# A change to a kernel

A Trainium2 kernel in Tile. Each change is traced through the code before it is run; then its result is given, and at the end why.

## The inputs

From the reference program:

~~~python
D_MODEL = 2048
BATCH = 1
SEQ = 256
DEPTH = 1
DEC_BATCH = 8
DEC_SEQ = 1
PAST_LEN = 2048
PAGE_SIZE = 128
D_MIX = D_MODEL
D_A = D_MIX // 2
D_B = D_MIX - D_A
H_A = 4
DK = D_A // H_A
DV = D_A // H_A
G_B = 8
CONV_W = 3
D_FF = 5504
CHUNK = 64
GATE_CAP = 15.0
EPS = 1e-6
D_IN_TOT = 4 * D_A + 2 * H_A + 3 * D_B
kernel_name = "hymba_mlstm_shortconv_macaron_step"
_drawn_inputs = setup_inputs
def setup_inputs(seed: int = 0) -> dict:
    key = jax.random.key(seed)
    ks = iter(jax.random.split(key, 32))
    f32 = jnp.float32
    def nrm(shape, scale):
        return jax.random.normal(next(ks), shape, f32) * scale
    def gain(shape):
        return 1.0 + nrm(shape, 0.05)
    b_in = jax.random.normal(next(ks), (DEPTH, H_A), f32) * 0.1
    b_fg = 3.0 + jax.random.normal(next(ks), (DEPTH, H_A), f32) * 0.1
    return {
        "x_prompt": nrm((BATCH, SEQ, D_MODEL), 1.0),
        "x_sample": nrm((DEC_BATCH, DEC_SEQ, D_MODEL), 1.0),
        "state_mlstm_C": nrm((DEPTH, DEC_BATCH, H_A, DK, DV), 0.1),
        "state_mlstm_n": nrm((DEPTH, DEC_BATCH, H_A, DK), 0.1),
        "state_mlstm_m": nrm((DEPTH, DEC_BATCH, H_A), 1.0),
        "state_conv": nrm((DEPTH, DEC_BATCH, CONV_W - 1, D_B), 1.0),
        "norm_ffn1": gain((DEPTH, D_MODEL)),
        "ffn1_gate": nrm((DEPTH, D_MODEL, D_FF), D_MODEL ** -0.5),
        "ffn1_up": nrm((DEPTH, D_MODEL, D_FF), D_MODEL ** -0.5),
        "ffn1_down": nrm((DEPTH, D_FF, D_MODEL), D_FF ** -0.5),
        "norm_mix": gain((DEPTH, D_MODEL)),
        "w_in": nrm((DEPTH, D_MODEL, D_IN_TOT), D_MODEL ** -0.5),
        "b_gates": jnp.concatenate([b_in, b_fg], axis=-1),
        "conv_w": nrm((DEPTH, CONV_W, D_B), CONV_W ** -0.5),
        "conv_b": nrm((DEPTH, D_B), 0.02),
        "norm_mlstm": gain((DEPTH, D_A)),
        "norm_conv": gain((DEPTH, D_B)),
        "w_out": nrm((DEPTH, D_MIX, D_MODEL), D_MIX ** -0.5),
        "norm_ffn2": gain((DEPTH, D_MODEL)),
        "ffn2_gate": nrm((DEPTH, D_MODEL, D_FF), D_MODEL ** -0.5),
        "ffn2_up": nrm((DEPTH, D_MODEL, D_FF), D_MODEL ** -0.5),
        "ffn2_down": nrm((DEPTH, D_FF, D_MODEL), D_FF ** -0.5),
        "norm_final": gain((D_MODEL,)),
    }
def setup_inputs(seed=0):
    import zlib
    import numpy as np
    out = dict(_drawn_inputs(seed))
    spreads = {}
    factors = {'conv_b': 4.82, 'norm_mlstm': 3.775, 'norm_ffn2': 3.65}
    for name, (base, spread) in spreads.items():
        noise = np.random.default_rng([zlib.crc32(name.encode()), seed]).standard_normal(out[name].shape)
        drawn = base * np.exp(spread * noise) if base else spread * noise
        out[name] = __import__('jax').numpy.asarray(drawn.astype(out[name].dtype))
    for name, factor in factors.items():
        out[name] = (out[name] * factor).astype(out[name].dtype)
    return out
~~~

## The kernel

This version passes the check below. Parts that the changes do not touch are left out, as marked.

~~~python
from contextlib import ExitStack
import concourse.bass as bass
import concourse.tile as tile
from concourse import mybir
from concourse.masks import make_identity
from concourse._compat import with_exitstack
F32 = mybir.dt.float32
F32R = mybir.dt.float32r
F16 = mybir.dt.float16
AF = mybir.ActivationFunctionType
ALU = mybir.AluOpType
D = 2048
KB = D // 128
SEQ = 256
NS = 8
T = SEQ + NS
DFF = 5504
NFB = DFF // 128
# ... lines 19 to 24 left out
WK = 8
WARM = 29
SW, SX, S3 = 2.0**14, 2.0**8, 2.0**8
SA = {"1": 2.0**9, "2": 2.0**7}
SEEN = 16
# ... lines 30 to 32 left out
SPANS = [slice(128, T), slice(0, 128)]
# ... lines 34 to 36 left out
SEVEN = list(range(7, 22, 3)) + list(range(22, NFB, 3))
TH = T // 2
# ... lines 39 to 47 left out
MIX_ORDER = "h0 c0 h1 c1 c2 h2 c3 c4 h3 c5 c6 c7 o0 o1 o2 o3 o4 o5 o6 o7".split()
# ... lines 49 to 51 left out
def weight_plan(a, apart=()):
    plan = []
    def add(key, src, n, m=128):
        parts = -(-n // WK)
        cut = [n * i // parts for i in range(parts + 1)]
        for k0, k1 in zip(cut, cut[1:]):
            plan.append((key, src[:, k0:k1, :], k1 - k0, m, 1))
    def ffn(layer, first):
        gu, d = a[f"w{layer}gu"], a[f"w{layer}d"]
        for half, blocks in enumerate(HALVES):
            for j in blocks:
                if j >= first and j not in apart:
                    add((layer, "g", j), gu[j, 0], KB)
                    add((layer, "u", j), gu[j, 1], KB)
            for db in range(KB):
                b0, b1 = blocks[0], blocks[-1] + 1
                add((layer, "d", half, db), d[db][:, b0:b1, :], b1 - b0)
    four = a["w1gu"][0:2].rearrange("j g p k m -> p (j g) k m")
    for k0, nk, j0, nj in FIRST:
        plan.append(("four", four[:, j0 : j0 + nj, k0 : k0 + nk, :], nj * nk, 128, nj))
    ffn("1", 2)
    add("gates", a["wg"], KB, 64)
    for item in MIX_ORDER:
        for b in mix_blocks(item):
            add(("in", b), a["win"][b], KB)
    half = KB // 2
    for k0 in (0, half):
        for db in range(2):
            add(("out", db), a["wout"][db][:, k0 : k0 + half], half)
    for db in range(2, KB):
        add(("out", db), a["wout"][db], KB)
    ffn("2", 0)
    return plan
def hymba_step(tc: tile.TileContext, a: dict):
    nc = tc.nc
    with tc.tile_pool(name="shared", bufs=1) as pool:
# ... lines 88 to 96 left out
        with tc.If(again == 0, preferred_fallthrough_block=False, label="held") as held:
            pass
        with held.Else():
            step(tc, a, shared)
@with_exitstack
def step(ctx: ExitStack, tc: tile.TileContext, a: dict, shared, bad=None):
# ... lines 103 to 105 left out
    half_size = bad is not None
    PART = F16 if half_size else F32R
    sw, sx, s3 = (SW, SX, S3) if half_size else (1.0, 1.0, 1.0)
    sa = SA if half_size else {"1": 1.0, "2": 1.0}
    AHEAD = 5 if half_size else 2
    queue = nc.gpsimd if half_size else nc.sync
    side = nc.gpsimd if half_size else nc.vector
    const = ctx.enter_context(tc.tile_pool(name="const", bufs=1))
    hpool = ctx.enter_context(tc.tile_pool(name="hpool", bufs=1))
    xpool = ctx.enter_context(tc.tile_pool(name="xpool", bufs=1))
    wpool = ctx.enter_context(tc.tile_pool(name="wpool", bufs=3))
    tmp = ctx.enter_context(tc.tile_pool(name="tmp", bufs=2))
    psum = ctx.enter_context(tc.tile_pool(name="psum", bufs=4, space=PSUM))
# ... lines 119 to 121 left out
    for kb in range(0, KB, 2):
        t = hpool.tile([128, 2, T], F32, name=f"h{kb}", tag=f"h{kb}")
        hpair.append(t)
        h += [t[:, 0, :], t[:, 1, :]]
    bg = const.tile([64, 1], F32, name="bg")
    queue.dma_start(bg, a["bg"])
# ... lines 128 to 130 left out
    if half_size:
# ... lines 132 to 138 left out
    if half_size:
        for _ in range(WARM):
            idle = psum.tile([128, 512], F32, tag="ps", name="idle", bufs=8)
# ... lines 142 to 145 left out
    for n, g in ((D, 1.0 / (sw * sx)), (D, 1.0), (HD, 1.0), (128, 1.0)):
# ... lines 147 to 150 left out
    if half_size:
        gains = const.tile([128, V_FIN], F32, name="gains")
    if half_size:
# ... lines 154 to 159 left out
    plan = weight_plan(a, SEVEN if half_size else ())
    ready = []
    def high(dst, src, scale=1.0):
        if half_size or not isinstance(scale, float):
            nc.scalar.activation(dst, src, AF.Copy, scale=scale)
        else:
            nc.scalar.copy(dst, src)
    def low(dst, src, hi, scale=1.0):
        hi = hi if half_size else hi.bitcast(F32)
        if half_size or not isinstance(scale, float):
            nc.vector.scalar_tensor_tensor(
                dst, src, scale, hi, op0=ALU.mult, op1=ALU.subtract
            )
        else:
            nc.vector.tensor_tensor(dst, src, hi, op=ALU.subtract)
    def fetch():
        if not plan:
            return
        key, src, n, m, several = plan.pop(0)
        raw = wpool.tile([128, WK, 128], F32, tag="wraw", name="wraw", bufs=AHEAD + 1)[:, :n, :m]
        dst = raw.rearrange("p (f k) m -> p f k m", f=several) if several > 1 else raw
        nc.sync.dma_start(dst, src)
        hi = wpool.tile([128, WK, 128], PART, tag="whi", name="whi", bufs=AHEAD + 1)
        lo = wpool.tile([128, WK, 128], PART, tag="wlo", name="wlo", bufs=AHEAD + 1)
# ... lines 184 to 195 stand in the diff
    def tick(step=None):
        if step is None:
            seq[0] = int(seq[0]) + 1
        else:
            seq[0] += step
        for fn, args in agenda.pop(seq[0], []):
            fn(*args)
    def bank():
        return psum.tile([128, 512], F32, tag="ps", name="ps", bufs=8)
    def three(ps, wh, wl, xk, first, last):
        nc.tensor.matmul(ps, wh, xk[:, 0, :], start=first, stop=False)
        nc.tensor.matmul(ps, wh, xk[:, 1, :], start=False, stop=False)
        nc.tensor.matmul(ps, wl, xk[:, 0, :], start=False, stop=last)
    def product(key, x, order, m=128):
        tick()
# ... lines 211 to 217 stand in the diff
            for i in range(n):
                three(
# ... lines 220 to 288 stand in the diff
            return lambda k: forms[k][:, :, n]
        work = (
            (p, 1, lambda k: x[k][:, :, left]), (p, 0, lambda k: x[k + 8][:, :, left]),
            (r, 0, form(3)),
        )
        if c == 1:
            work = (
                (q, 0, lambda k: x[k][:, :, right]), (q, 2, form(1)), (q, 1, form(0)),
                (p, 2, form(2)),
            )
        for f, (ps, col, b) in enumerate(work):
            out = ps[:, col * TH : (col + 1) * TH]
            for k in range(8):
                for term, (w, part) in enumerate(((hi, 0), (hi, 1), (lo, 0))):
                    nc.tensor.matmul(
                        out, w[:, f, k, :], b(k)[:, part, :], start=(k + term == 0),
                        stop=(k == 7 and term == 2),
                    )
            if f == 1:
                tick(0.5)
    def product_beside(key, x):
# ... lines 310 to 316 stand in the diff
            for k in range(0, n, 4):
                for term, (w, part) in enumerate(((hi, 0), (hi, 1), (lo, 0))):
                    for c in range(4):
                        nc.tensor.matmul(
                            ps[32 * c : 32 * c + 32], w[:, k + c, :32],
                            x[k0 + k + c][:, part, :], start=(k0 + k + term == 0),
                            stop=(k0 + k + 4 == KB and term == 2), tile_position=(0, 32 * c),
                        )
            if k0 + n < KB:
                fetch()
        return ps
    def products2(keys, x, order):
        ps = [bank()[:, :T] for _ in keys]
        k = 0
# ... lines 331 to 337 stand in the diff
                for i in range(n):
                    three(
                        ps[j], hi[:, i, :], lo[:, i, :], x[order[k + i]], k + i == 0,
                        k + i == len(order) - 1,
                    )
                fetch()
                if j == 0:
                    tick(0.5)
            k += n
        return ps
    def products_by_span(keys, x, order, spans):
        if len(spans) == 1:
            for key in keys:
                yield key, spans[0], product(key, x, order)
            return
        held = {key: [] for key in keys}
        for _ in range(len(ready) + len(plan)):
            if not ready:
                fetch()
            tile_ = ready.pop(0)
            held[tile_[0]].append(tile_)
            fetch()
        for cols in spans:
            for key in keys:
# ... lines 362 to 364 left out
                for n_, (_, hi, lo, n) in enumerate(held[key]):
                    for i in range(n):
                        three(
                            ps, hi[:, i, :], lo[:, i, :], x[order[k]][:, :, cols], k == 0,
                            k == len(order) - 1,
# ... lines 370 to 373 left out
                yield key, cols, ps
    def products4(x, ahead):
        ps = [bank()[:, :T] for _ in range(4)]
        ahead(FIRST[0])
        fetch()
        for g, (k0, nk, j0, nj) in enumerate(FIRST):
# ... lines 380 to 382 left out
            else:
                while len(ready) < AHEAD + 1:
                    fetch()
            _, hi, lo, _ = ready.pop(0)
            for n, (w, part) in enumerate(((hi, 0), (hi, 1), (lo, 0))):
# ... lines 388 to 394 left out
    def t264(tag, bufs=2, p=128):
        return tmp.tile([p, T], F32, tag=tag, name=tag, bufs=bufs)
    def split(dst, src, scale):
        high(dst[:, 0, :], src, scale)
        low(dst[:, 1, :], src, dst[:, 0, :], scale)
    stat = squares = None
    stats, norms, verdicts = [], [], []
    if half_size:
# ... lines 403 to 405 left out
        twins = const.tile([128, 2, 2 * len(SEVEN)], F32, name="twins")
        twin = iter(range(2 * len(SEVEN)))
    def watch(ps, rows=None):
        if half_size:
            j, n = len(stats), ps.shape[-1]
            stats.append(j)
            for r in rows or [slice(0, 128)]:
                nc.vector.tensor_reduce(
                    stat[r, j : j + 1], ps[r, n - SEEN : n], axis=mybir.AxisListType.X,
                    op=ALU.add, apply_absolute_value=True,
                )
    def watch_norm(ssum):
        if half_size:
            j = 2 * len(norms)
            norms.append(j)
            for i, op in enumerate((ALU.min, ALU.add)):
                nc.vector.tensor_reduce(
                    squares[:, j + i : j + i + 1], ssum, axis=mybir.AxisListType.X, op=op
                )
    def judge_pairs(pairs):
        one, other = pairs[:, 0], pairs[:, 1]
        n = one.shape[-1]
        ok = tmp.tile([128, 3, n], F32, tag="okp", name="okp", bufs=1)
# ... lines 429 to 440 left out
        nc.vector.tensor_reduce(all_ok, ok, axis=mybir.AxisListType.XY, op=ALU.min)
        verdicts.append(all_ok)
    def judge(x, bounds):
        n = x.shape[-1]
        ok = tmp.tile([128, NSTAT], F32, tag="ok", name="ok", bufs=1)[:, :n]
# ... lines 446 to 450 left out
        nc.vector.tensor_reduce(all_ok, ok, axis=mybir.AxisListType.X, op=ALU.min)
        verdicts.append(all_ok)
    def rsqrt(out, ssum, n, g=1.0, later=False):
        s = rs[n, g]
        w = ssum.shape[-1]
        narrow = w <= NS
        def part(tag):
            if narrow:
                return tmp.tile([128, NS], F32, tag=tag + "8", name=tag + "8", bufs=2)
            return t264(tag, 1)
        y = part("rs_y")
        nc.scalar.activation(
            y[:, :w], ssum, AF.Abs_reciprocal_sqrt, bias=eps[n, g], scale=1.0 / (n * s * s)
        )
        def newton():
# ... lines 466 to 469 left out
            nc.vector.scalar_tensor_tensor(
                q[:, :w], ssum, n * EPS, q[:, :w], op0=ALU.add, op1=ALU.mult
            )
            nc.vector.scalar_tensor_tensor(
                out, q[:, :w], 3.0 * n * s * s, y[:, :w], op0=ALU.add, op1=ALU.mult
# ... lines 475 to 478 left out
    def column_sums(*src):
        ps = bank()[:, : src[0].shape[-1]]
        for i, s in enumerate(src):
            nc.tensor.matmul(ps, ones, s, start=(i == 0), stop=(i == len(src) - 1))
        return ps
    class Norm:
        def __init__(self, tag, col):
            self.tag, self.col, self.x, self.acc = tag, col, [None] * KB, None
            self.forms = []
        def block(self, kb):
            self.cut(kb)
            self.square(kb)
        def cut(self, kb):
            x = xpool.tile([128, 2, T], PART, tag=f"x{kb}", name=f"x{self.tag}{kb}")
            gain = gains[:, self.col + kb : self.col + kb + 1]
            if half_size and self.col == V_N1 and kb == 0:
                nc.vector.tensor_scalar(
                    x[:, 0, :], h[0], vecs[:, self.col : self.col + 1], sx, op0=ALU.mult,
                    op1=ALU.mult,
                )
                nc.vector.tensor_scalar_mul(gains, vecs[:, :V_FIN], sx)
                low(x[:, 1, :], h[0], x[:, 0, :], gain)
            else:
                split(x, h[kb], gain)
# ... lines 503 to 522 stand in the diff
            side.tensor_tensor(sq, h[kb], h[kb], op=ALU.mult)
            if new:
                self.acc = sq
            else:
                side.tensor_tensor(self.acc, self.acc, sq, op=ALU.add)
        def square_pairs(self, pool, pairs):
            for i in pairs:
                sq = pool.tile([128, 2, T], F32, tag=f"f{i}", name=f"sq{i}")
                nc.scalar.activation(sq, hpair[i], AF.Square)
                if i == 0:
                    self.acc = sq
                else:
                    nc.vector.tensor_tensor(self.acc, self.acc, sq, op=ALU.add)
                if i == KB // 2 - 1:
                    acc = t264("acc", 1)
                    nc.vector.tensor_tensor(acc, self.acc[:, 0], self.acc[:, 1], op=ALU.add)
                    self.acc = acc
        def finish_span(self, cols, *rest):
            self.ssum = column_sums(self.acc[:, cols], *rest)
            newton = rsqrt(self.r[:, cols], self.ssum, D, later=True)
            if half_size:
                j = len(stats)
                stats.append(j)
                nc.scalar.activation(
                    t264("ta")[:, : cols.stop - cols.start], self.ssum, AF.Copy, scale=2.0**10,
# ... lines 548 to 550 left out
        def finish(self, *rest):
            self.r = t264("rstd", 1)
            self.ssum = column_sums(self.acc, *rest)
            rsqrt(self.r, self.ssum, D, 1.0 / (sw * sx))
            at(2, watch_norm, self.ssum)
    def ffn(layer, norm, done, start=None, end=None):
        with ExitStack() as stack:
            apool = stack.enter_context(tc.tile_pool(name=f"act_{norm.tag}", bufs=1))
            norm.fpool = fpool = stack.enter_context(
                tc.tile_pool(name=f"forms_{norm.tag}", bufs=1)
            )
            early = {}
            def gate_up(j, which):
                return early.pop((j, which), None) or product((layer, which, j), norm.x, range(KB))
            first = True
            seven = {}
# ... lines 567 to 601 stand in the diff
                        order += [("seven", i, j, 0)]
                    elif half_size and j - 2 in SEVEN:
                        order += [("seven", i - 2, j - 2, 1), ("one", i, j, 0)]
                    else:
                        order += [("one", i, j, 0)]
                for kind, i, j, c in order:
# ... lines 608 to 614 stand in the diff
                    if first and start is not None:
                        ps4 = start()
                        for n, ps in enumerate(ps4):
                            early[n // 2, "gu"[n % 2]] = ps
                        for step, pairs in ((0, (0, 1, 2)), (1, (3, 4)), (1.5, (5, 6)), (2, (7,))):
                            at(step, norm.square_pairs, fpool, pairs)
                        tick(0)
                        for which in "gu":
# ... lines 623 to 629 stand in the diff
                        first = False
                    zg = t264("ta")
                    nc.vector.tensor_tensor(zg, pg, norm.r, op=ALU.mult)
                    watch(pg)
                    sg = t264("tb")
                    nc.scalar.activation(sg, zg, AF.Silu)
                    pu = gate_up(j, "u")
                    zu = t264("tc")
                    nc.vector.tensor_tensor(zu, pu, norm.r, op=ALU.mult)
# ... lines 639 to 644 stand in the diff
                        h[db], ps, 0.5 / (sw * sa[layer]), h[db], op0=ALU.mult, op1=ALU.add
                    )
                    if half == 1:
                        done(db)
                    watch(ps)
                if apart:
                    keys = [(layer, "d", half, db) for db in range(KB - apart, KB)]
                    end(keys, act, list(blocks), 0.5 / (sw * sa[layer]))
    n1 = Norm("1", V_N1)
    def ahead(part):
        k0, n, j0, _ = part
        if j0 == 0:
            if k0:
                nc.sync.dma_start(
                    hpair[k0 // 2][:, k0 % 2 : k0 % 2 + n, :], a["xt"][:, k0 : k0 + n, :]
                )
            for kb in range(k0, k0 + n):
                n1.cut(kb)
# ... lines 663 to 668 stand in the diff
        bank=bank, at=at, tick=tick, queue=queue, side=side,
        beyond=beyond, half_size=half_size,
        watch=watch, high=high, low=low, PART=PART, s3=s3,
        out_scale=1.0 / (sw * s3),
    ))
    nf = Norm("f", V_FIN)
    spans = SPANS if half_size else [slice(0, T)]
    nf.r = t264("rstd", 1)
    def gained(kb, cols):
        gain = vecs[:, V_FIN + kb : V_FIN + kb + 1]
        nc.scalar.activation(h[kb][:, cols], h[kb][:, cols], AF.Copy, scale=gain)
    def done(kb):
        nf.square(kb)
        gained(kb, slice(0, T))
    def scaled(i, cols, dma):
        t = hpair[i][:, :, cols]
        r = nf.r[:, cols].unsqueeze(1).to_broadcast([128, 2, cols.stop - cols.start])
# ... lines 686 to 688 left out
    def end(keys, act, order, scale):
        sums, late = [], []
        def early_span(cols, sums):
            nf.finish_span(cols, *sums)()
# ... lines 693 to 695 left out
            late.append(cols)
        for key, cols, ps in products_by_span(keys, act, order, spans):
            db = key[-1]
            t = h[db][:, cols]
            nc.vector.scalar_tensor_tensor(t, ps, scale, t, op0=ALU.mult, op1=ALU.add)
            sq = t264("sq")[:, : cols.stop - cols.start]
            nc.vector.tensor_tensor(sq, t, t, op=ALU.mult)
            sums.append(sq)
            if cols is spans[0]:
# ... lines 705 to 707 left out
            elif cols is not spans[-1]:
                at(1.5, early_span, cols, sums)
                sums = []
        newton = nf.finish_span(cols, *sums)
# ... lines 712 to 717 left out
    def judge_early():
        early.append(len(stats))
        judge(stat[:, : early[0]], SUMS)
        judge(squares, SQUARES)
        judge(twins.rearrange("p g n -> p (g n)"), SUMS)
        judge_pairs(twins)
    def judge_late():
        late = stat[:, early[0] : len(stats)]
        n = len(stats) - early[0]
        ok = tmp.tile([128, 2, n], F32, tag="ok", name="ok", bufs=1)
# ... lines 728 to 737 left out
    if half_size:
# ... lines 739 to 743 left out
    if half_size:
# ... lines 745 to 748 left out
        tc.mark_branch_hint_location("held", "LikelyTaken", engines=BRANCHING)
        tc.no_sync_barrier()
    for i in range(1 + half_size, NP):
        scaled(i, cols, queues[i])
def mix(tc, a, nm, n2, h, e):
    nc = tc.nc
    const, tmp, psum, vecs, zeros, ones = (
        e["const"], e["tmp"], e["psum"], e["vecs"], e["zeros"], e["ones"])
    ident, bg = e["ident"], e["bg"]
    product, split, rsqrt, column_sums, t264 = (
        e["product"], e["split"], e["rsqrt"], e["column_sums"], e["t264"])
    bank, at, tick, queue, side = e["bank"], e["at"], e["tick"], e["queue"], e["side"]
    watch, high, low, PART = e["watch"], e["high"], e["low"], e["PART"]
    all_k = range(KB)
    def project(b, out=None, tag="ta"):
        ps = product(("in", b), nm.x, all_k)
        z = out if out is not None else t264(tag)
# ... lines 766 to 769 left out
    keep = outer.enter_context(tc.tile_pool(name="keep", bufs=1))
    x3 = [None] * 16
    for cb in range(8):
        x3[8 + cb] = keep.tile([128, 2, T], PART, tag=f"yb{cb}", name=f"yb{cb}")
    ha = [keep.tile([128, 2, T], F32, tag=f"ha{i}", name=f"ha{i}") for i in range(NH)]
    inner = ExitStack()
    mp = inner.enter_context(tc.tile_pool(name="mixp", bufs=1))
    def gates_scaled():
        nc.vector.tensor_tensor(zg, psg, nm.r[:64], op=ALU.mult)
        watch(psg, [slice(0, 4), slice(32, 36)])
    zg = t264("ta", p=64)
    if e["half_size"]:
        rows64 = mp.tile([128, 64], F32, name="rows64")
        nc.vector.memset(rows64, 0.0)
        for g in range(2):
            nc.vector.tensor_reduce(
                rows64[:, 32 * g : 32 * g + 16],
                ident.rearrange("p (c g r) -> p g r c", c=4, g=2)[:, g],
                axis=mybir.AxisListType.X, op=ALU.add,
            )
        beside = e["product_beside"]("gates", nm.x)
        parts = t264("tb")
        nc.scalar.copy(parts, beside)
        psg = bank()[:64, :T]
        def gates_add():
            nm.finish()
            nc.tensor.matmul(psg, rows64, parts, start=True, stop=True)
# ... lines 797 to 804 left out
    gl = mp.tile([64, T], F32, name="gl")
    la, lb, lc = (t264(tag, p=64) for tag in ("sq", "tc", "yc"))
    f = slice(32, 64)
# ... lines 808 to 817 left out
    queue.dma_start(m0, a["m0"])
    buf = mp.tile([128, 8, NS, 2], F32, name="buf")
    queue.dma_start(buf, a["conv0"])
    ua = mp.tile([128, 8, SEQ + 2 + 3 * NS], F32, name="ua")
    uas = ua[:, :, SEQ + 2 :].rearrange("p c (b j) -> p c b j", j=3)
    side.memset(ua[:, :, 0:2], 0.0)
    at(2, lambda: side.tensor_copy(uas[:, :, :, 0:2], buf))
# ... lines 825 to 835 left out
    def gates_series():
        for n in (13, 11, 9, 7, 5, 3):
            nc.vector.scalar_tensor_tensor(
                lc[f], lc[f], 1.0 / n, lb[f], op0=ALU.add, op1=ALU.mult
            )
    def gates_rows():
        nc.vector.scalar_tensor_tensor(lc[f], lc[f], 1.0, la[f], op0=ALU.add, op1=ALU.mult)
        nc.vector.tensor_scalar_min(lb[f], gl[f], 0.0)
        nc.vector.scalar_tensor_tensor(gl[f], lc[f], -2.0, lb[f], op0=ALU.mult, op1=ALU.add)
        nc.vector.tensor_copy(rows[:, 0, :], gl[32:36, :SEQ])
        nc.vector.tensor_tensor_scan(
            rows[:, 1, :], rows[:, 0, :], gl[0:4, :SEQ], 0.0, op0=ALU.add, op1=ALU.max
        )
        queue.dma_start(drows, rows)
        queue.dma_start(a["m_p"], rows[:, 1, SEQ - 1 : SEQ])
    def gates_by_token():
        pst = bank()
        for sb in range(2):
            nc.tensor.transpose(
                pst[:, 64 * sb : 64 * sb + 64], gl[:, 128 * sb : 128 * sb + 128], ident[:64, :64]
            )
        nc.tensor.transpose(pst[:8, 128:192], gl[:, SEQ:T], ident[:64, :64])
        for sb in range(2):
            nc.tensor.transpose(
                pst[:, 192 + 4 * sb : 196 + 4 * sb], rows[:, 1, 128 * sb : 128 * sb + 128],
# ... lines 861 to 870 left out
        nc.vector.tensor_tensor(mi, gs[:, 32:36], m0, op=ALU.add)
        nc.vector.tensor_tensor(ms, mi, gs[:, 0:4], op=ALU.max)
        nc.vector.tensor_tensor(si, mi, ms, op=ALU.subtract)
        nc.vector.tensor_tensor(wi, gs[:, 0:4], ms, op=ALU.subtract)
        nc.scalar.activation(sm[:, 2:4, :], sm[:, 2:4, :], AF.Exp)
        nc.scalar.activation(em, ms, AF.Exp, scale=-1.0)
        queue.dma_start(dsi, si)
        queue.dma_start(sib, dsi.partition_broadcast(128))
        queue.dma_start(a["m_s"], ms)
    for n, fn in (
        (2, gates_cap), (3, gates_log), (3, gates_series), (4, gates_rows), (5.5, gates_by_token)
    ):
        at(n, fn)
    class Head:
        def __init__(self, hd):
            self.hd = hd
            self.n = mp.tile([8, HD], F32, tag="n", name="n")
            queue.dma_start(self.n, a["n0"][:, hd])
# ... lines 889 to 897 left out
            for n, b in enumerate(head_blocks(hd)):
                t = mp.tile([128, T], F32, tag=f"qkv{n}", name="qkv", bufs=2)
                qkv.append(project(b, out=t))
# ... lines 901 to 926 left out
            at(13.5, self.norm)
            at(14.5, self.scale)
        def load_decays(self):
            self.bc = mp.tile([128, 2, SEQ], F32, tag="bc", name="bc", bufs=1)
            queue.dma_start(self.bc, drows[self.hd].partition_broadcast(128))
        def mask_log_f(self):
            self.ex = []
            for sb in range(2):
                w = SEQ - 128 * sb
                x = mp.tile([128, w], F32, tag=f"ex{sb}", name="ex", bufs=2)
                if e["half_size"]:
                    nc.gpsimd.affine_select(
                        x, self.bc[:, 0, 128 * sb :], pattern=[[1, w]], compare_op=ALU.is_gt,
                        fill=0.0, base=0, channel_multiplier=-1,
                    )
                else:
                    nc.vector.tensor_tensor(
                        x, self.bc[:, 0, 128 * sb :], e["beyond"][:, :w], op=ALU.mult
                    )
                self.ex.append(x)
        def decays(self):
            for sb, x in enumerate(self.ex):
                w = SEQ - 128 * sb
                nc.vector.tensor_tensor_scan(
                    x, x, zeros[:, :w], icol[:, sb, self.hd : self.hd + 1],
                    op0=ALU.add, op1=ALU.add,
                )
                nc.vector.tensor_tensor(x, x, self.bc[:, 1, 128 * sb :], op=ALU.subtract)
# ... lines 955 to 957 left out
        def mask_decays(self):
            for x in self.ex:
                if e["half_size"]:
# ... lines 961 to 968 left out
        def scores(self):
            self.ps = ps = bank()
            for sb in range(2):
                w = SEQ - 128 * sb
                for i in range(2):
                    nc.tensor.matmul(
                        ps[:, 256 * sb : 256 * sb + w],
                        self.k[i][:, 128 * sb : 128 * sb + 128], self.q[i][:, 128 * sb : SEQ],
                        start=(i == 0), stop=(i == 1),
                    )
        def weigh(self):
            self.p = []
            for sb in range(2):
                w = SEQ - 128 * sb
                t = mp.tile([128, w], F32, tag=f"p{sb}", name="p")
                nc.vector.scalar_tensor_tensor(
                    t, self.ps[:, 256 * sb : 256 * sb + w], 1.0 / 16.0, self.ex[sb],
                    op0=ALU.mult, op1=ALU.mult,
                )
                self.p.append(t)
        def by_token(self):
            self.pk, self.pv = pk, pv = bank(), bank()
            for sb in range(2):
                for i in range(2):
                    c = slice(256 * sb + 128 * i, 256 * sb + 128 * i + 128)
                    s = slice(128 * sb, 128 * sb + 128)
                    nc.tensor.transpose(pk[:, c], self.k[i][:, s], ident)
                    nc.tensor.transpose(pv[:, c], self.v[i][:, s], ident)
        def keys_values(self):
            pk, pv = self.pk, self.pv
            self.vt = vt = mp.tile([128, 2, HD + 1], F32, tag="vt", name="vt")
            side.memset(vt[:, :, HD : HD + 1], 1.0)
            self.kt = kt = mp.tile([128, 2, HD], F32, tag="kt", name="kt")
            for sb in range(2):
                w = SEQ - 128 * sb
                nc.vector.tensor_scalar(
                    kt[:, sb, :], pk[:, 256 * sb : 256 * sb + 256],
                    self.ex[sb][:, w - 1 : w], 1.0 / 16.0, op0=ALU.mult, op1=ALU.mult,
                )
            nc.scalar.copy(vt[:, :, :HD], pv.rearrange("p (s c) -> p s c", s=2))
        def outputs(self):
            self.po = [bank()[:, : HD + 1] for _ in range(2)]
            for tb, po in enumerate(self.po):
                for sb in range(tb + 1):
                    c = 128 * (tb - sb)
                    nc.tensor.matmul(
                        po, self.p[sb][:, c : c + 128], self.vt[:, sb, :],
                        start=(sb == 0), stop=(sb == tb),
                    )
        def size(self):
            self.den = mp.tile([128, 2], F32, tag="den", name="den", bufs=2)
            for tb, po in enumerate(self.po):
                nc.scalar.activation(self.den[:, tb : tb + 1], po[:, HD : HD + 1], AF.Abs)
# ... lines 1022 to 1024 left out
        def spread(self):
            self.ss = ss = mp.tile([128, 2], F32, tag="ss", name="ss", bufs=2)
            for tb, po in enumerate(self.po):
                junk = mp.tile([128, HD], F32, tag="jkh", name="jkh")
                nc.scalar.activation(
                    junk, po[:, :HD], AF.Square, scale=self.den[:, tb : tb + 1],
                    accum_out=ss[:, tb : tb + 1],
                )
        def root(self):
            self.rt = mp.tile([128, 2], F32, tag="rt", name="rt", bufs=2)
            self.newton_t = rsqrt(self.rt, self.ss, HD, later=True)
        def normed(self):
# ... lines 1037 to 1039 left out
            for tb, po in enumerate(self.po):
                nc.scalar.activation(
                    ht[:, tb, :], po[:, :HD], AF.Copy, scale=self.rt[:, tb : tb + 1]
                )
        def by_channel(self):
            self.pt = pt = bank()
            for eb in range(2):
                for tb in range(2):
                    nc.tensor.transpose(
                        pt[:, 256 * eb + 128 * tb : 256 * eb + 128 * tb + 128],
                        self.ht[:, tb, 128 * eb : 128 * eb + 128], ident,
# ... lines 1051 to 1055 left out
        def state(self):
            self.pc = []
            for db in range(2):
                pc = bank()
                self.pc.append(pc)
                for sb in range(2):
                    nc.tensor.matmul(
                        pc[:, : HD + 1], self.kt[:, sb, 128 * db : 128 * db + 128],
                        self.vt[:, sb, :], start=(sb == 0), stop=(sb == 1),
                    )
        def keep_state(self):
# ... lines 1067 to 1069 left out
            queue.dma_start(a["c_p"][:, self.hd], co)
        def samples(self):
            self.pq = pq = bank()
            for i in range(2):
                nc.tensor.transpose(
                    pq[:8, 128 * i : 128 * i + 128], self.q[i][:, SEQ:T], ident
# ... lines 1076 to 1149 left out
        def norm(self):
            self.rs = mp.tile([128, NS], F32, tag="rs8", name="rs8")
            sums = column_sums(self.sq[:, 0, :], self.sq[:, 1, :])
# ... lines 1153 to 1159 left out
    class Conv:
# ... lines 1161 to 1202 left out
        def sums(self):
# ... lines 1204 to 1211 left out
        def high(self):
            high(x3[8 + self.cb][:, 0, :], self.y, e["s3"])
        def low(self):
            t = x3[8 + self.cb]
            low(t[:, 1, :], self.y, t[:, 0, :], e["s3"])
    class Gate:
        def __init__(self, ob):
            self.ob = ob
            self.z = project(O + ob, tag="zo" if e["half_size"] else "ta")
            steps = (1, 1.5, 2, 2) if ob == last[-1] else (1.5, 2, 2.5, 3)
# ... lines 1222 to 1250 left out
    with tc.tile_pool(name="x3a", bufs=1, reuse_waits="tile") as x3p:
# ... lines 1252 to 1262 left out
        order = list(range(8, 16)) + list(range(8))
# ... lines 1264 to 1276 left out
def kernel(**inputs):
# ... lines 1278 to 1294 left out
    order = list(range(8, 16)) + list(range(8))
# ... lines 1296 to 1340 left out
~~~

## The check

Each version is built for the chip and then run in the instruction-level simulator with its race detector on. The run must end, and the outputs must be finite and agree with the reference within bounds. A version can fail by a data race, a semaphore race, a deadlock, NaN or inf, wrong values, a read of memory that it has not written, or a refusal by the build. The simulator fills memory that was never written with NaN and refuses most reads of bytes that still belong to an earlier tile. Tile gives a tile its slot at its first write; tiles of one tag take their slots in the order in which the code first writes them, while other ready work may be reordered; a deadlock over slots is found when the kernel is built. The race detector takes semaphore waits and drains, with what follows from them, as order. Queue order serves between TensorE's matmuls and transposes, except in the row-tile case below; on another engine it does not order a compute instruction's write after an earlier compute instruction's read, whatever the distance. It also counts as data races, when nothing orders them, two engines on one PSUM bank and 32-partition quadrant, reads included; two matmuls from different row tiles of one tiling mode into one bank and quadrant; and two Pool instructions in which different Q7 cores both read or both write the same 16 partitions, the cores being counted from each operand's start partition. A wait on an engine's compute instruction covers its earlier compute instructions. Most reads of SBUF or PSUM bytes last written under another tensor's name are refused, padding included.

## Change 1, to the kernel above

~~~diff
--- before.py
+++ after.py
@@ -184,12 +184,23 @@
         pairs = [(raw, (hi, lo), slice(0, m))]
         if half_size and key == "gates":
             pairs = [(raw[:, :, 32 * g :], (hi, lo), slice(16 * g, 16 * g + 16)) for g in (0, 1)]
+        lows = []
         for src, (h_, l_), cols in pairs:
             h_, l_ = h_[:, :n, cols], l_[:, :n, cols]
             src = src[:, :, : cols.stop - cols.start]
             high(h_, src, sw)
-            low(l_, src, h_, sw)
-        ready.append((key, hi, lo, n))
+            lows.append((l_, src, h_, sw))
+        release()
+        held.append((lows, (key, hi, lo, n)))
+        if not lag[0]:
+            release()
+    held, lag = [], [False]
+    def release():
+        for lows, tile_ in held:
+            for x in lows:
+                low(*x)
+            ready.append(tile_)
+        held.clear()
     seq, agenda = [0], {}
     def at(delta, fn, *args):
         agenda.setdefault(int(seq[0]) + delta, []).append((fn, args))
@@ -211,7 +222,7 @@
         ps = bank()[:m, :T]
         k, half = 0, 0.5
         while k < len(order):
-            while plan and len(ready) < AHEAD:
+            while plan and len(ready) + len(held) < AHEAD:
                 fetch()
             got, hi, lo, n = ready.pop(0)
             assert got == key, (got, key)
@@ -220,69 +231,70 @@
                     ps, hi[:, i, :m], lo[:, i, :m], x[order[k]], k == 0, k == len(order) - 1
                 )
                 k += 1
-            if k < len(order):
+            if k < len(order) or lag[0]:
                 fetch()
-            if pieces:
-                next(pieces[0], None)
+            prepare_step()
             tick(half)
             half = 0
         return ps
-    pieces, formed = [], ([], [])
+    steps, step_no, step_end, formed = {}, [None], [0], {}
     def prepare(pool, layer):
         gu = a[f"w{layer}gu"]
+        ks = [slice(0, 4), slice(4, 8)]
+        raws = [None, None]
+        steps.clear()
+        step_no[0] = None
         def load(j, c):
-            raw = pool.tile([128, 4, 4, 128], F32, tag="raw", name="sraw", bufs=2)
+            raws[c] = raw = pool.tile([128, 4, 4, 128], F32, tag="raw", name="sraw", bufs=2)
             for g in range(2):
                 blocks = gu[j, g].rearrange("p (s k) m -> p s k m", s=2)
-                nc.sync.dma_start(raw[:, 2 * g : 2 * g + 2], blocks[:, :, 4 * c : 4 * c + 4, :])
-            return raw
-        raws = [load(SEVEN[0], c) for c in range(2)]
+                queue.dma_start(raw[:, 2 * g : 2 * g + 2], blocks[:, :, ks[c], :])
+        def blocks(j, c):
+            if c == 0:
+                formed[j, 0] = [
+                    pool.tile([128, 3, 8, 128], PART, tag=f"sa{i}", name=f"sa{i}")
+                    for i in range(2)
+                ]
+            high(formed[j, 0][0][:, :, ks[c]], raws[c][:, 0:3], sw)
+        def blocks_low(j, c):
+            hi, lo = formed[j, 0]
+            low(lo[:, :, ks[c]], raws[c][:, 0:3], hi[:, :, ks[c]], sw)
+        sums = [None]
+        def all_sums(j, c):
+            raw = raws[c]
+            if c == 0:
+                formed[j, 1] = [
+                    pool.tile([128, 4, 8, 128], PART, tag=f"sb{i}", name=f"sb{i}")
+                    for i in range(2)
+                ]
+            sums[0] = s = pool.tile([128, 4, 4, 128], F32, tag="ssum", name="ssum")
+            nc.vector.tensor_tensor(s[:, 2], raw[:, 2], raw[:, 3], op=ALU.add)
+            nc.vector.tensor_tensor(s[:, 3], s[:, 2], raw[:, 1], op=ALU.subtract)
+            nc.vector.tensor_tensor(
+                s[:, 0:2], raw[:, 0:4:2],
+                s[:, 3].unsqueeze(1).to_broadcast([128, 2, 4, 128]), op=ALU.subtract,
+            )
+            high(formed[j, 1][0][:, :, ks[c]], s, sw)
+        def sums_low(j, c):
+            hi, lo = formed[j, 1]
+            low(lo[:, :, ks[c]], sums[0], hi[:, :, ks[c]], sw)
         for n, j in enumerate(SEVEN):
-            after = SEVEN[n + 1 : n + 2]
-            while formed[0]:
-                yield
-            ahi, alo = (
-                pool.tile([128, 3, 8, 128], PART, tag=f"sa{i}", name=f"sa{i}") for i in range(2)
-            )
+            for s, fn, c in (
+                (2, blocks, 0), (3, blocks_low, 0), (3, blocks, 1), (4, blocks_low, 1),
+                (5, all_sums, 0), (6, sums_low, 0), (7, all_sums, 1), (8, sums_low, 1),
+            ):
+                steps.setdefault(8 * n + s - (3 if n == 0 else 0), []).append((fn, j, c))
             for c in range(2):
-                k = slice(4 * c, 4 * c + 4)
-                high(ahi[:, :, k], raws[c][:, 0:3], sw)
-                low(alo[:, :, k], raws[c][:, 0:3], ahi[:, :, k], sw)
-                if c == 0:
-                    yield
-            formed[0].append((ahi, alo))
-            for c in range(2):
-                k = slice(4 * c, 4 * c + 4)
-                raw = raws[c]
-                sums = pool.tile([128, 4, 4, 128], F32, tag="ssum", name="ssum")
-                nc.vector.tensor_tensor(sums[:, 2], raw[:, 2], raw[:, 3], op=ALU.add)
-                nc.vector.tensor_tensor(sums[:, 3], sums[:, 2], raw[:, 1], op=ALU.subtract)
-                yield
-                while formed[1]:
-                    yield
-                if c == 0:
-                    bhi, blo = (
-                        pool.tile([128, 4, 8, 128], PART, tag=f"sb{i}", name=f"sb{i}")
-                        for i in range(2)
-                    )
-                nc.vector.tensor_tensor(
-                    sums[:, 0:2], raw[:, 0:4:2],
-                    sums[:, 3].unsqueeze(1).to_broadcast([128, 2, 4, 128]), op=ALU.subtract,
-                )
-                high(bhi[:, :, k], sums, sw)
-                yield
-                low(blo[:, :, k], sums, bhi[:, :, k], sw)
-                if after:
-                    raws[c] = load(after[0], c)
-                if c == 0:
-                    yield
-            formed[1].append((bhi, blo))
-            yield
-    def chunk_by_seven(c, x, forms, banks):
+                s = -4 if n == 0 else 8 * n + (-2, -1)[c]
+                steps.setdefault(s, []).append((load, j, c))
+    def prepare_step():
+        if step_no[0] is not None and step_no[0] < step_end[0]:
+            for fn, j, c in steps.get(step_no[0], ()):
+                fn(j, c)
+            step_no[0] += 1
+    def chunk_by_seven(j, c, x, forms, banks):
         tick()
-        while not formed[c]:
-            next(pieces[0])
-        hi, lo = formed[c].pop(0)
+        hi, lo = formed.pop((j, c))
         p, q, r = banks
         left, right = slice(0, TH), slice(TH, T)
         def form(n):
@@ -310,7 +322,7 @@
         tick()
         ps = bank()[:, :T]
         for k0 in range(0, KB, WK):
-            while plan and len(ready) < AHEAD:
+            while plan and len(ready) + len(held) < AHEAD:
                 fetch()
             got, hi, lo, n = ready.pop(0)
             assert got == key and n == WK, (got, key, n)
@@ -331,7 +343,7 @@
         while k < len(order):
             tick()
             for j, key in enumerate(keys):
-                while plan and len(ready) < AHEAD:
+                while plan and len(ready) + len(held) < AHEAD:
                     fetch()
                 got, hi, lo, n = ready.pop(0)
                 assert got == key, (got, key)
@@ -503,20 +515,23 @@
             self.x[kb] = x
             return x
         def form(self, k):
-            b = tmp.tile([128, 4, TH], F32, tag="form_b", name="form_b", bufs=1)
-            t = tmp.tile([128, 4, TH], F32, tag="form_t", name="form_t", bufs=1)
+            b = tmp.tile([128, 7, TH], F32, tag="y7", name="form_b", bufs=1)
+            t = tmp.tile([128, 4, TH], F32, tag="form_t", name="form_t", bufs=2)
             for i, kb in enumerate((k + 8, k)):
                 nc.scalar.activation(
                     b[:, 2 * i : 2 * i + 2].rearrange("p s t -> p (s t)"), h[kb], AF.Copy,
                     scale=gains[:, self.col + kb : self.col + kb + 1],
                 )
-            nc.vector.tensor_tensor(t[:, 0:2], b[:, 1:4:2], b[:, 0:2], op=ALU.subtract)
-            nc.vector.tensor_tensor(t[:, 2], b[:, 3], t[:, 0], op=ALU.subtract)
-            nc.vector.tensor_tensor(t[:, 3], t[:, 2], b[:, 2], op=ALU.subtract)
+            side.tensor_tensor(t[:, 0:2], b[:, 1:4:2], b[:, 0:2], op=ALU.subtract)
+            side.tensor_tensor(t[:, 2], b[:, 3], t[:, 0], op=ALU.subtract)
+            side.tensor_tensor(t[:, 3], t[:, 2], b[:, 2], op=ALU.subtract)
+            self.parts = t
+        def form_split(self, k):
+            t = self.parts
             x = self.fpool.tile([128, 2, 4, TH], PART, tag=f"f{k}", name=f"f{k}")
             high(x[:, 0], t)
-            low(x[:, 1], t, x[:, 0])
             self.forms.append(x)
+            at(0.5 if seq[0] == int(seq[0]) else 1, low, x[:, 1], t, x[:, 0])
         def square(self, kb):
             new = self.acc is None
             sq = t264("acc", 1) if new else t264("sq")
@@ -567,35 +582,42 @@
             def activated(j, i, zu, sg):
                 nc.vector.tensor_tensor(zu, zu, sg, op=ALU.mult)
                 act[j] = t = apool.tile([128, 2, T], PART, tag=f"a{i}", name=f"a{i}")
-                split(t, zu, sa[layer])
+                high(t[:, 0, :], zu, sa[layer])
+                rest = t[:, 1, :], zu, t[:, 0, :], sa[layer]
+                if lag[0] and j < blocks[-1] - 2:
+                    at(1.5, low, *rest)
+                else:
+                    low(*rest)
             def by_seven(j, i):
                 p, q, r = (b[:, : 3 * TH].rearrange("p (n t) -> p n t", n=3) for b in seven[j])
                 m1 = tmp.tile([128, TH], F32, tag="m1", name="m1", bufs=1)
                 nc.scalar.copy(m1, p[:, 0])
                 y = tmp.tile([128, 7, TH], F32, tag="y7", name="y7", bufs=1)
+                z = y[:, 0:4].rearrange("p (g s) t -> p g (s t)", g=2)
+                sg = t264("tb")
                 def twice(v):
                     return v.unsqueeze(1).to_broadcast([128, 2, TH])
-                nc.vector.tensor_tensor(y[:, 0:5:4], p[:, 1:3], twice(m1), op=ALU.add)
-                nc.vector.tensor_tensor(y[:, 5:7], q[:, 1:3], twice(y[:, 4]), op=ALU.add)
-                nc.vector.tensor_tensor(y[:, 1:4:2], q[:, 0:2], y[:, 5:7], op=ALU.add)
-                nc.vector.tensor_tensor(y[:, 2], y[:, 6], r[:, 0], op=ALU.subtract)
-                n = next(twin)
-                nc.vector.tensor_reduce(
-                    twins[:, :, n], y[:, 1:4:2, TH - SEEN :], axis=mybir.AxisListType.X,
-                    op=ALU.add, apply_absolute_value=True,
-                )
-                z = y[:, 0:4].rearrange("p (g s) t -> p g (s t)", g=2)
-                nc.vector.tensor_tensor(
-                    z, z, norm.r.unsqueeze(1).to_broadcast([128, 2, T]), op=ALU.mult
-                )
-                sg = t264("tb")
-                nc.scalar.activation(sg, z[:, 0], AF.Silu)
-                activated(j, i, z[:, 1], sg)
+                def halves():
+                    nc.vector.tensor_tensor(y[:, 0:5:4], p[:, 1:3], twice(m1), op=ALU.add)
+                    nc.vector.tensor_tensor(y[:, 5:7], q[:, 1:3], twice(y[:, 4]), op=ALU.add)
+                    nc.vector.tensor_tensor(y[:, 1:4:2], q[:, 0:2], y[:, 5:7], op=ALU.add)
+                    nc.vector.tensor_tensor(y[:, 2], y[:, 6], r[:, 0], op=ALU.subtract)
+                    nc.vector.tensor_reduce(
+                        twins[:, :, next(twin)], y[:, 1:4:2, TH - SEEN :],
+                        axis=mybir.AxisListType.X, op=ALU.add, apply_absolute_value=True,
+                    )
+                    nc.vector.tensor_tensor(
+                        z, z, norm.r.unsqueeze(1).to_broadcast([128, 2, T]), op=ALU.mult
+                    )
+                    nc.scalar.activation(sg, z[:, 0], AF.Silu)
+                at(1, halves)
+                at(2, activated, j, i, z[:, 1], sg)
             if half_size:
                 spool = stack.enter_context(tc.tile_pool(name=f"seven_{norm.tag}", bufs=1))
-                pieces[:] = [prepare(spool, layer)]
+                prepare(spool, layer)
             for half, blocks in enumerate(HALVES):
                 act = {}
+                step_end[0] = 8 * len(SEVEN)
                 order = []
                 for i, j in enumerate(blocks):
                     if half_size and j in SEVEN:
@@ -608,7 +630,7 @@
                     if kind == "seven":
                         if c == 0:
                             seven[j] = [bank() for _ in range(3)]
-                        chunk_by_seven(c, norm.x, norm.forms, seven[j])
+                        chunk_by_seven(j, c, norm.x, norm.forms, seven[j])
                         if c == 1:
                             by_seven(j, i)
                         continue
@@ -623,7 +645,17 @@
                             early[2, which] = product((layer, which, 2), norm.x, range(KB))
                     if half_size and j == 3:
                         for k in range(8):
-                            at(k + 1, norm.form, k)
+                            if k:
+                                at((1.5, 2.5, 3, 4, 4.5, 5.5, 6)[k - 1], norm.form_split, k - 1)
+                            at((1, 1.5, 2.5, 3, 4, 4.5, 5.5, 6)[k], norm.form, k)
+                        at(6.5, norm.form_split, 7)
+                        for fn, *what in steps.pop(-4):
+                            fn(*what)
+                    if half_size and j == SEVEN[0] - 3:
+                        step_no[0] = -4
+                    if half_size and half == 0 and j == blocks[-1]:
+                        step_end[0] = step_no[0]
+                    lag[0] = half_size and j >= 3
                     pg = gate_up(j, "g")
                     if first:
                         norm.finish()
@@ -639,6 +671,10 @@
                     activated(j, i, zu, sg)
                     watch(pu)
                 apart = 2 if half == 1 and end is not None else 0
+                if half == 0 and half_size:
+                    step_end[0] += 4
+                lag[0] = False
+                release()
                 for db in range(KB - apart):
                     ps = product((layer, "d", half, db), act, list(blocks))
                     nc.vector.scalar_tensor_tensor(
@@ -663,6 +699,7 @@
     nm = Norm("m", V_MIX)
     ffn("1", n1, nm.block, lambda: products4(n1.x, ahead))
     n2 = Norm("2", V_N2)
+    step_no[0] = None
     mix(tc, a, nm, n2, h, dict(
         const=const, tmp=tmp, psum=psum, ident=ident, ones=ones, zeros=zeros, vecs=vecs, bg=bg,
         product=product, product_beside=product_beside, products2=products2, split=split, rsqrt=rsqrt, column_sums=column_sums, t264=t264,
~~~

### Trace

1. The hunks, in order.
- `fetch`: `low` on `wlo` is postponed by one fetch through `held`, `lag` and `release()`. Tags `wraw`, `whi`, `wlo` have 6 slots at half size.
- `product`, `product_beside`, `products2`: the refill test counts `len(held)`; `product` calls `prepare_step()` once per weight tile.
- `prepare`: the generator becomes a table `steps` over tags `raw` (2 slots), `sa*`, `sb*`, `ssum` (1 slot each), and its DMAs go on `queue`.
- `chunk_by_seven`: takes `formed.pop((j, c))`.
- `form`: `b` moves to tag `y7`, `form_t` gets 2 slots, the subtractions go to `side`; `form_split` is new.
- `activated`, `by_seven`: parts are postponed through `at`.
- The ffn loop: `step_no`, `step_end` and `lag` are set; `release()` follows the gate/up blocks; `step_no[0] = None` comes before `mix`.

2. Can `held` starve `ready` or the slots? At half size AHEAD = 5. The test `len(ready) + len(held) < AHEAD` leaves at least 4 tiles in `ready` before the pop while the plan lasts. One popped tile, at most 4 others and the newly fetched one make 6, which matches `bufs=AHEAD + 1`. `fetch` returns without `release()` on an empty plan, but the down tiles still follow the gate/up tiles, and `lag[0] = False; release()` comes before them. At full size `lag` stays False and the release is immediate. This closes.

3. Does the form agenda pair its tiles correctly? From S0 at j=3, forms fall at 1, 1.5, 2.5, 3, 4, 4.5, 5.5, 6. Each split is appended at the next form's time, ahead of that form, so `self.parts` is still the earlier one. `form_split(1)` at 2.5 puts its `low` at 3, appended behind form 3. The third-index `form_t` therefore wants t1's slot before t1's last read is written in the code. Is this a slot deadlock? That `low` sits on VectorE, needs only t1 and `x[:, 0]`, and does not depend on the blocked Pool write, so it remains ready work. The same pattern recurs at 4.5 and 6. The last `low` falls at S0+7, while j=7 starts at S0+9. The new Pool operands are SBUF F32 with start partition 0, and the Trainium skill's GPSIMD page bars PSUM and warns of reads across cores; each core here stays on its own partitions.

4. Does `by_seven` keep its banks and temporaries? Chunk 1 of j=7 runs at some integer S. `halves` runs at S+1, at the opening tick of 9's gate product; `activated` runs at S+2, at the opening tick of 9's up product. `sg` and 9's own `tb` tile fill 2 slots. `y7` is read last at S+2, and the next user comes after j=10's second chunk. The three seven banks plus two or three product banks fit in 8. It closes.

5. The step table, first trips. NFB = 5504/128 = 43. `SEVEN` is 7, 10, 13, 16, 19 and then 22, 25, 28, 31, 34, 37, 40: 12 entries. For n=0 the keys are s-3: blocks 0 at -1, low 0 and blocks 1 at 0, low 1 at 1, sums at 2, 3, 4, 5. The loads sit under -4 and are popped at j=3. `step_no` becomes -4 at j=4. A gate or up product has 16/8 = 2 tiles, so a "one" block runs 4 steps: j=4 runs -4 to -1, j=5 runs 0 to 3, j=6 runs 4 to 7. Chunk (7,0) finds its tiles complete, and so does (7,1).

6. A middle trip. j=8 runs 8 to 11, j=9 runs 12 to 15, j=11 begins with 16. For n=1 the keys are 10, 11, 11, 12, 13, 14, 15, 16. The last, `sums_low` of c=1 at 16, runs in j=11, before chunk (10,1) at j=12. The reload of `raw` c=1 at key 15 is appended after `all_sums` c=1 at 15, so it takes the slot in proper order. Each n thus finishes at 8n+8, in the cycle after its own eight.

7. The half boundary. HALVES is left out. The freeze at `blocks[-1]` and the later `step_end[0] += 4` only move four steps into the down products; at the start of either half, `step_end[0] = 8 * len(SEVEN)` sets the bound again. Its exact place does not alter that bound.

8. The last trip. For n=11, j=40, the keys are 90, 91, 91, 92, 93, 94, 95 and 8*11+8 = 96. The bound is 8*12 = 96. Is key 96 ever run? `prepare_step` tests `step_no[0] < step_end[0]`; step 95 runs and raises `step_no` to 96, then 96 < 96 is false. The only increase of the bound is guarded by `half == 0`, and the later assignment at `blocks[-1]` carries the same guard. No other line calls `sums_low`. So `(sums_low, 40, 1)` is never issued.

9. Who writes the missing bytes? `formed[40, 1]` takes new `sb0` and `sb1` tiles at key 93. `high` fills both halves of `sb0` (93, 95), and `sums_low` at 94 fills `sb1[:, :, 0:4]`. Nothing writes `sb1[:, :, 4:8]` in this tile. At j=42 the order holds `("seven", i - 2, 40, 1)`, since 40 is in `SEVEN`. `formed.pop((40, 1))` succeeds, because the entry was made at 93. The matmuls loop `for k in range(8)` with term 2 using `lo` as `w[:, f, k, :]`, so k = 4 to 7 read the unwritten half. `sb1` has one slot, and those bytes still belong to j=37's tile.

10. Could this surface only as slightly wrong numbers? The stale residuals are small, but the simulator refuses this read of bytes belonging to an earlier tile, so the refusal would precede any comparison. It occurs already in the first ffn at half size, on every schedule. No certain fault found above is met earlier; the slot inversion of step 3 closed. The forecast is a read of another tile's data in the low part of the last seven-product block.

Verdict before the run: it reads memory that it has not written, or goes out of bounds (chance of passing: 4 in 100).

### Result

The version read memory that it had not written, or went out of bounds.

~~~text
RuntimeError: Attempt to read data for sbuf tensor sb1_7998 (id: 862) accessed memory that's potentially conflicting with
  - sb1_7518 (line 267, id: 818)
~~~

## Trying a fix

Steps 8 and 9 found this fault. In the message, `sb1_7998` fits the tile of j=40 being read, and `sb1_7518` the tile of j=37 still owning the bytes. A repair can let key 96 run; the bound in the ffn loop is the line at fault.

~~~diff
--- before.py
+++ after.py
@@ -618,5 +618,5 @@
             for half, blocks in enumerate(HALVES):
                 act = {}
-                step_end[0] = 8 * len(SEVEN)
+                step_end[0] = 8 * len(SEVEN) + 1
                 order = []
                 for i, j in enumerate(blocks):
~~~

With bound 97, blocks 38 and 39 run steps 88 to 95, and key 96 runs in j=41, before chunk (40, 1) at j=42. `sums[0]` then still holds the sums of step 95, and no load lies at key 96. The first half likely still freezes at 44, so its order is unchanged. No extra tile is needed. The remaining risk is a fault later in the run that the refusal hid, such as a race in the postponed work. Chance of passing: 82 in 100.

The patched version passed the check.

The patched version passed (not run on a chip), and it cures the fault: key 96 now runs before its reader. Nothing of the change is given up. By the code, moving `(8, sums_low, 1)` to 7 would also serve (not run), but would drop that step's postponement. The forecast's "blocks 38 and 39 run steps 88 to 95", like its freeze at 44, rests on the left-out `HALVES`. The pass shows no later fault in the simulator.

## Why change 1 failed

The deciding rule is the stated check's: most reads of bytes that still belong to an earlier tile are refused, and this matmul's read is one of them.

A chip has no such refusal. By the code it would multiply by another block's residuals, finite but wrong by a small amount (not run).

The old generator had no step bound: `while not formed[c]: next(pieces[0])` drove it until both halves were made.

The trace in hindsight. The forecast was right, by the real cause. Step 8 decided it, and step 9 followed the missing write to the read.

Three statements are false. Step 6 says "Each n thus finishes at 8n+8"; n=0 is shifted by 3 and finishes at key 5, as step 5 lists, so the formula gives the last key from n=1 to n=11, and in the failed version n=11 never finishes, because key 96 is not run. Step 3 says that "Each split is appended at the next form's time"; the last, `at(6.5, norm.form_split, 7)`, has no next form. Step 4 says that `y7` "is read last at S+2". There `activated` runs with `lag[0]` true and passes `zu = z[:, 1]`, a view of `y7`, to `at(1.5, low, *rest)`, so the last read is at S+3.5. The next `y7` is first written by the `halves` of block 10 at S+7, so the conclusion of step 4 holds. The verdict depends on none of the three.

Step 7 rested on the left-out `HALVES`. Step 10's "already in the first ffn" is not named by the message. The patched version's pass settles the doubts of steps 2 to 4 for the simulator: the `held` queue, the `form_t` order and the banks of `by_seven` stand unchanged there.

To carry over. When a generator becomes a numbered step table with an upper bound, compute the largest key of the last item and compare it with the bound's strict test, then check that the step runs before the tile's reader.
